# A change to a kernel

A Trainium2 kernel in Tile. Each change is traced through the code before it is run; then its result is given, and at the end why.

## The inputs

From the reference program:

~~~python
D_MODEL = 1024
BATCH = 1
SEQ = 256
DEPTH = 2
N_EVEN = (DEPTH + 1) // 2
N_ODD = DEPTH // 2
DN_ALPHA = (2.0 * DEPTH) ** 0.25
DN_BETA = (8.0 * DEPTH) ** -0.25
LN_EPS = 1e-5
NEG = -1e30
Q_BLOCK = 128
GM_WIDTH = D_MODEL // 2
GM_GROUPS = 4
GM_GROUP_DIM = GM_WIDTH // GM_GROUPS
GM_CHUNK = 128
MLA_HEADS = 8
MLA_NOPE = 64
MLA_ROPE = 32
MLA_V = 64
MLA_Q_RANK = D_MODEL // 4
MLA_KV_RANK = D_MODEL // 8
ROPE_BASE = 10000.0
AB_IN = 2 * GM_WIDTH + MLA_Q_RANK + MLA_KV_RANK + MLA_ROPE
AB_MIX = GM_WIDTH + MLA_HEADS * MLA_V
AB_SPLITS = (GM_WIDTH, 2 * GM_WIDTH, 2 * GM_WIDTH + MLA_Q_RANK,
             2 * GM_WIDTH + MLA_Q_RANK + MLA_KV_RANK)
NSA_HEADS = 16
NSA_GROUPS = 2
NSA_HPG = NSA_HEADS // NSA_GROUPS
NSA_DH = 64
NSA_CMP_LEN = 32
NSA_CMP_STRIDE = 16
NSA_CMP_HIDDEN = 256
NSA_SEL_LEN = 64
NSA_TOPK = 8
NSA_SEL_QBLOCK = 64
NSA_WINDOW = 512
NSA_BRANCHES = 3
NSA_KV = NSA_GROUPS * NSA_DH
C_MIX = NSA_HEADS * NSA_DH
NSA_FORCE = 1e4
MOE_GROUPS = 4
~~~

The reference program's inputs, by name, type and shape:

~~~text
x: float32 [1, 256, 1024]
positions: int32 [1, 256]
ab_w_in: float32 [1, 1024, 1440]
ab_gm_ln_g: float32 [1, 512]
ab_gm_ln_b: float32 [1, 512]
ab_gm_ws: float32 [1, 4, 128, 128]
ab_gm_bs: float32 [1, 4, 128]
ab_mla_q_norm: float32 [1, 256]
ab_mla_kv_norm: float32 [1, 128]
ab_mla_w_uq: float32 [1, 256, 768]
ab_mla_w_uk: float32 [1, 128, 512]
ab_mla_w_uv: float32 [1, 128, 512]
ab_w_o: float32 [1, 1024, 1024]
c_w_in: float32 [1, 1024, 1840]
c_cmp_pos: float32 [1, 2, 32, 64]
c_w_ck1: float32 [1, 2048, 256]
c_w_ck2: float32 [1, 256, 64]
c_w_cv1: float32 [1, 2048, 256]
c_w_cv2: float32 [1, 256, 64]
c_gate_b: float32 [1, 48]
c_w_o: float32 [1, 1024, 1024]
moe_w_rg: float32 [2, 1024, 4]
moe_b_rg: float32 [2, 4]
moe_w_re: float32 [2, 1024, 32]
moe_b_re: float32 [2, 32]
moe_w_gate: float32 [2, 32, 1024, 256]
moe_w_up: float32 [2, 32, 1024, 256]
moe_w_down: float32 [2, 32, 256, 1024]
ln1_g: float32 [2, 1024]
ln1_b: float32 [2, 1024]
ln2_g: float32 [2, 1024]
ln2_b: float32 [2, 1024]
~~~

## The kernel

This version passes the check below. Parts that the changes do not touch are left out, as marked.

~~~python
import math
from contextlib import ExitStack
from functools import partial
import numpy as np
import concourse.bass as bass
import concourse.tile as tile
from concourse import mybir
from concourse.masks import make_identity
F32 = mybir.dt.float32
F32R = mybir.dt.float32r
BF16 = mybir.dt.bfloat16
I32 = mybir.dt.int32
AF = mybir.ActivationFunctionType
ALU = mybir.AluOpType
AX = mybir.AxisListType.X
PSUM = bass.MemoryType.PSUM
SEQ, D = 256, 1024
ALPHA = float(4.0 ** 0.25)
EPS = 1e-5
NEG = -1e30
KC = D // 128
HEADS0, NOPE, ROPE = 8, 64, 32
SCALE0 = float((NOPE + ROPE) ** -0.5)
SCALE1 = 0.125
NBLK = 15
GELU_A = math.sqrt(0.044715)
GELU_B = math.sqrt(2.0 / math.pi)
NQ = 8
NR = 40
RING = 21
BUFS = (4, 4)
SM = (14, 5)
# ... lines 33 to 38 stand in the diff
         + [(f"WO{i}", 2048) for i in range(4)],
         [("KVC", 2048), ("NAT0", 1216), ("NAT1", 1472), ("KSW", 2048), ("CK0", 2048), ("CK1", 2048), ("CV0", 2048),
          ("CV1", 2048)] + [(f"Q{i}", 2048) for i in range(4)] + [(f"WO{i}", 2048) for i in range(4)])
ORDER = ("A0 P xTl P P A1 P V0 V1 U0 P U1 P xTh yTh P X P qT UQ UKV Z kT Y SG WO1 P yTl P P M M M WO3 P WO2 M  "
         "M M WO0 M M M P M M M P M P M P M M",
         "NAT1 P P NAT0 P KSW xTl xTh P P KVC P Q0 P P X Z P QA Y Q1 P P P CK0 CK1 CV1 CV0 Q2 P P QB Q3 M P M  "
         "M WO0 P M P M M WO2 M M P WO1 M WO3 M M P M M P M M M M M")
WARM = (4, 0)
W1 = (7, 0)
AUTO = (6, 7)
PV = (1,)
WP = ()
POOL = ((1, 3), (9, 10))
PLAN = dict(p=[-4.8, 1.9, 5.2, 7.3, 10.0, 15.9, 18.9, 24.2, 28.5, 36.3, 40.5, 46.0], spl=2.6, pq=0.65,
            nat=8.5, blk=[6.0, 15.5], cmp=[15.1, 17.1], key=10.2,
            net=[20.0, 20.4, 22.1, 22.5, 24.6, 25.1, 26.5], qe=2.4,
            cm=[[29.1, 30.3, 31.3, 32.3], [54.8, 55.7, 55.8, 58.4]],
            b=[22.2, 28.0, 35.7, 43.1, 50.6, 57.9, 63.5, 73.7], s=[-1.7, 0.0, 1.5], hi=1.1, ex=1.1, we=2.3,
# ... lines 57 to 71 stand in the diff
        for n in range(NBLK):
# ... lines 73 to 78 stand in the diff
    c[:, C_FRQ] = np.tile(freq, 8)
    for r in (0, 64):
        c[r:r + 32, C_FRQ + 1] = 0.25
        c[r:r + 32, C_FRQ + 2] = math.pi / 2
        c[r:r + 64, C_FRQ + 3] = 1.0
        c[r + 32:r + 48, C_FRQ + 3] = -1.0
    mask = np.where(p[:, None] >= p[None, :], 0.0, NEG)
    return c, np.concatenate([p[:, None] < p[None, :], mask], 1).astype(np.float32)
class Ring:
    def __init__(self, pool, nc, size):
        self.pool, self.nc = pool, nc
        self.items, self.tiles, self.at = [], {}, 0
        self.places = list(range(size))
    def add(self, key, src=None, cols=2048, dtype=F32):
        self.items.append((key, src, cols, dtype))
    def pump(self, upto=None):
        while self.at < len(self.items) and self.places and (upto is None or self.at < upto):
            key, src, cols, dtype = self.items[self.at]
            place = self.places.pop(0)
            t = self.pool.tile([128, 2048], dtype, name=f"ring{self.at}", tag=f"ring{place}", bufs=1)
# ... lines 99 to 104 left out
    def renew(self, key, dtype):
        place = self.tiles[key][1]
        self.renewed = getattr(self, "renewed", 0) + 1
        t = self.pool.tile([128, 2048], dtype, name=f"renewed{self.renewed}", tag=f"ring{place}", bufs=1)
        self.tiles[key] = (t, place)
    def free(self, *keys):
        self.places += [self.tiles[key][1] for key in keys]
        self.pump()
def trunk(ctx, tc, a, out):
    nc = tc.nc
    consts = ctx.enter_context(tc.tile_pool(name="consts", bufs=1))
    ringp = ctx.enter_context(tc.tile_pool(name="ring", bufs=1))
    work = ctx.enter_context(tc.tile_pool(name="work", bufs=1))
    psum = ctx.enter_context(tc.tile_pool(name="psum", bufs=1, space=PSUM))
    V, S, G, T = nc.vector, nc.scalar, nc.gpsimd, nc.tensor
    cnt = [0]
    def nm(p):
        cnt[0] += 1
        return f"{p}_{cnt[0]}"
    def w4(dt=F32):
        return work.tile([128, 1024], dt, name=nm("w4"), tag="w4", bufs=2)
    def p2(dt=F32):
        return work.tile([128, 512], dt, name=nm("p2"), tag="p2", bufs=BUFS[0])
# ... lines 128 to 131 left out
    def sm(n):
        size = 18 if n <= 18 else 64
        return work.tile([128, size], F32, name=nm("sm"), tag=f"s{size}", bufs={18: SM[0], 64: SM[1]}[size])[:, :n]
    def k1(dt=F32):
        return work.tile([128, 256], dt, name=nm("k1"), tag="k1", bufs=BUFS[1])
    def ps(tag):
        bufs = {"A": 2, "S": 2, "T": 2, "O": 1, "C": 1}[tag]
        return psum.tile([128, 512], F32, name=nm("ps" + tag), tag=tag, bufs=bufs)
    def mm(o, lhsT, rhs, start, stop):
        T.matmul(o, lhsT, rhs, start=start, stop=stop, skip_group_check=True)
    x = consts.tile([128, 2, D], F32, name="x")
    cst = consts.tile([128, C_END], F32, name="cst")
    tri = k1()
    posi = k1(I32)[:, 0:128]
# ... lines 146 to 150 left out
    ring = Ring(ringp, nc, RING)
    m0, m1, moe = a["m0"], a["m1"], a["moe"]
    pairs = [0, 0]
    def add(layer, names):
        slots = {n: (i, c) for i, (n, c) in enumerate(SLOTS[layer])}
        pre = 0
        for e in names.split():
# ... lines 158 to 165 left out
            elif e in slots:
                i, c = slots[e]
# ... lines 168 to 170 left out
        add_moe(layer, pre, 12 * len(QUADS[layer]))
        ring.add(("R", layer))
    def add_moe(l, lo, hi):
        for i in range(lo, hi):
            q = QUADS[l][i // 12]
            ring.add((l, q, i % 12), moe[l, q, i % 12])
    for l in range(2):
        add(l, ORDER[l])
    def load_router(l):
        wr[0] = work.tile([128, KC, NR], F32, name=f"wr{l}", tag="wr", bufs=1)
        nc.sync.dma_start(wr[0], a["wr"][l].rearrange("p (k n) -> p k n", k=KC))
    def first_loads():
# ... lines 183 to 189 left out
        dma(cst, a["cst"])
# ... lines 191 to 197 left out
    ident = consts.tile([128, 128], F32, name="ident")
# ... lines 199 to 207 left out
    def first_constants():
        make_identity(nc, ident)
        V.tensor_copy(idb, ident)
    def more_constants():
# ... lines 212 to 216 left out
        V.tensor_scalar(aident, ident, ALPHA, None, op0=ALU.mult)
        V.tensor_copy(maskb, tri[:, 128:256])
        V.tensor_copy(trib, tri[:, 0:128])
    def bcast_rows(o, row, n):
        for i in range(n):
            mm(o[:, i * 128:(i + 1) * 128], ident[:, row + i:row + i + 1].to_broadcast([128, 128]), vec, i == 0, True)
    def rsqrt(v, eps, scale=None):
        n = v.shape[-1]
        t, r = sm(n), sm(n)
        if scale is None:
            V.tensor_scalar(t, v, eps, None, op0=ALU.add)
        else:
            V.tensor_scalar(t, v, scale, eps, op0=ALU.mult, op1=ALU.add)
        G.tensor_tensor(r, t, mhalf[:, :n], op=ALU.pow)
        return r
    HALF = [slice(0, 512), slice(512, 1024)]
    turns = [0]
    def split(src, n, small=False, sub=None):
        if small:
            w = []
            turns[0] += 1
            for h in range(n // 512):
                w.append([quarter(small - 1, turns[0] % 2 * 2 + i) for i in range(2)] if h else (p2(F32R), p2(F32R)))
                evac_split(*w[h], src[:, HALF[h]])
# ... lines 241 to 244 left out
        S.activation(hi, src, AF.Copy)
        (sub or V).tensor_tensor(lo, src, hi.bitcast(F32), op=ALU.subtract)
        return key, (hi, lo)
    def evac_split(hi, lo, src):
        S.activation(hi, src, AF.Copy)
        V.tensor_tensor(lo, src, hi.bitcast(F32), op=ALU.subtract)
# ... lines 251 to 254 left out
    def transpose_x(h, l, t, f):
        p = ps("T")
        for i in range(4):
            k = 4 * f + i
            T.transpose(p[:, i * 128:(i + 1) * 128], x[:, t, k * 128:(k + 1) * 128], ident)
        sl = (slice(None), slice(4 * f, 4 * f + 4), slice(t * 128, (t + 1) * 128))
        p = p.rearrange("p (k n) -> p k n", k=4)
        S.activation(h[sl], p, AF.Copy)
        return lambda: V.tensor_tensor(l[sl], p, h[sl].bitcast(F32), op=ALU.subtract)
    def warm(n, tag="T"):
        if n == 0:
            return
        p = ps(tag)
# ... lines 268 to 272 left out
    class Fill:
# ... lines 274 to 283 left out
        def rest(self):
# ... lines 285 to 287 left out
    class Splits:
# ... lines 289 to 294 left out
        def ahead(self):
            if self.at < len(self.parts):
                key, c0, n, last = self.parts[self.at]
                self.ready.append(split(ring.get(key)[:, c0:c0 + n], n, self.layer + 1 if self.at in self.small else 0, G if self.at in self.pool else V))
                if last:
                    ring.free(key)
# ... lines 301 to 306 left out
        def done(self):
            key = self.out.pop(0)
            if key is not None:
                ring.free(key)
    def gelu2(o, src, n, shape=None):
        b, c = p2()[:, :n], p2()[:, :n]
        S.activation(b, src, AF.Square, scale=GELU_A)
        V.scalar_tensor_tensor(c, b, 1.0, src, op0=ALU.add, op1=ALU.mult)
        S.activation(b, c, AF.Tanh, scale=GELU_B)
# ... lines 316 to 319 left out
    def stats(src, st=None):
        if st is None:
            st = sm(12).rearrange("p (h s) -> p h s", h=2)
            for h in range(2):
                V.bn_stats(st[:, h], src[h])
        mv = sm(2)
        V.bn_aggr(mv, st)
        return mv[:, 0:1], rsqrt(mv[:, 1:2], EPS)
    def gain_bias(l):
        o = ring.get(("R", l))
        for i in range(4):
            p = ps("T")
            bcast_rows(p, 32 * l + 16 + 4 * i, 4)
            S.activation(o[:, 512 * i:512 * i + 512], p, AF.Copy)
        return o[:, 0:1024], o[:, 1024:2048]
    def router_prep(l):
        w = wr[0]
        g, b = [col[:, P_LN + 16 * l + 8 * j:P_LN + 16 * l + 8 * j + 8, None].to_broadcast([128, KC, NR]) for j in range(2)]
        t = p2()
        wb, sums = t[:, 0:KC * NR].rearrange("p (k n) -> p k n", k=KC), t[:, KC * NR:(KC + 2) * NR]
        G.tensor_tensor(wb, w, b, op=ALU.mult)
        G.tensor_tensor(w, w, g, op=ALU.mult)
        for i, v in enumerate((wb, w)):
            V.tensor_reduce(sums[:, i * NR:(i + 1) * NR], v.rearrange("p k n -> p n k"), axis=AX, op=ALU.add)
        p = ps("C")
        mm(p[:, 0:2 * NR], oneh.to_broadcast([128, 128]), sums, True, False)
        mm(p[:, 0:NR], ident[:, V_RB + l:V_RB + l + 1].to_broadcast([128, 128]), vec[:, 0:NR], False, True)
        r = work.tile([128, 2, NR], F32, name=nm("rb"), tag="rb", bufs=2)
# ... lines 348 to 354 left out
    def project(l):
        acc = [[ps("A"), ps("A")], [ps("S"), ps("S")]]
        ks = WO_ORDER[l]
        ws = Splits([((f"WO{k // 2}", l), k % 2 * 1024, 1024, k ^ 1 in ks[:j]) for j, k in enumerate(ks)], 1, SMALL, layer=l)
        ys = [y_parts(l, k) for k in range(KC)]
        held = []
        def products(t, i):
            k = ks[i]
            if i == 0:
                for h in range(2):
                    mm(acc[t][h], aident, x[:, t, HALF[h]], True, False)
            y = [part[:, t * 128:(t + 1) * 128] for part in ys[k]]
            for h in range(2):
                w = held[i][h] if i in SMALL else [part[:, HALF[h]] for part in held[i]]
                mm3(acc[t][h], y, w, False, i == KC - 1)
# ... lines 370 to 376 left out
        return acc, step, products
    def close_mixer(l, rb, acc, step, products):
        nn, nm_ = [], []
        def raw(t):
            for h in range(2):
                S.activation(x[:, t, HALF[h]], acc[t][h], AF.Copy)
            return x[:, t], *stats(acc[t])
        def affine(h, of):
            p = ps("T")
            bcast_rows(p, 32 * l + 8 * of + 4 * h, 4)
            for t in range(2):
                xs = x[:, t, HALF[h]]
                V.tensor_tensor(xs, xs, p, op=(ALU.mult, ALU.add)[of])
        affines = [partial(affine, h, of) for h in range(2) for of in range(2)]
        def normalise(t):
            n, mean, r = nn[t]
            nmr = sm(1)
            V.scalar_tensor_tensor(nmr, mean, -1.0, r, op0=ALU.mult, op1=ALU.mult)
            nm_.append(nmr)
            for h in range(2):
                S.activation(n[:, HALF[h]], n[:, HALF[h]], AF.Identity, bias=nmr, scale=r)
        def scaled(t, o):
            r, nmr = nn[t][2], nm_[t]
            lb, lg = sm(NR), sm(NR)
# ... lines 401 to 403 left out
        for j in range(AUTO[l], KC):
# ... lines 405 to 408 left out
        products(1, KC - LAG)
        o0 = logits(l, xt)
        for i in range(KC - LAG + 1, KC):
            products(1, i)
        ring.free(*[(k, l) for k in (("yTh", "yTl"), ("QA", "QB"))[l]], ("X", l))
        w32 = work.tile([128, 2, 32], F32, name=nm("w32"), tag="w32", bufs=1)
        lg0 = scaled(0, o0)
        nn.append(raw(1))
        acc2 = [[ps("A"), ps("A")], [ps("S"), ps("S")]]
        for h in range(2):
            mm(acc2[0][h], zerob, idb[:, None, :].to_broadcast([128, 4, 128]), True, False)
        warm(2)
        xt = transposed(nn[1][0], True)
        selb = work.tile([128, 2, 32], BF16, name=nm("selb"), tag="selb", bufs=1)
        weights0 = route(lg0, 0, selb, w32)
        normalise(1)
        o1 = logits(l, xt)
        for h in range(2):
# ... lines 427 to 433 stand in the diff
        warm(W1[1])
        c = P_LN + 16 * l
        xg = halves_of(w4())
        gain = col[:, c:c + 8], col[:, c + 8:c + 16]
        second = pick(dd, xg, gain)
        def rest():
# ... lines 440 to 446 stand in the diff
        for i, (t, h) in enumerate(steps):
            for t1, h1 in steps[begun:i + ahead]:
                V.scalar_tensor_tensor(x[:, t1, HALF[h1]], acc[t1][h1], mr[t1][0], g[:, HALF[h1]], op0=ALU.subtract, op1=ALU.mult)
            begun = max(begun, i + ahead)
            if i == 0:
                mean, r = mr[1]
                rest, nmr = x[:, 1, HALF[1]], sm(1)
                V.scalar_tensor_tensor(nmr, mean, -1.0, r, op0=ALU.mult, op1=ALU.mult)
                S.activation(rest, acc[1][1], AF.Identity, bias=nmr, scale=r)
                G.tensor_tensor(rest, rest, g[:, HALF[1]], op=ALU.mult)
                G.tensor_tensor(rest, rest, b[:, HALF[1]], op=ALU.add)
            V.scalar_tensor_tensor(x[:, t, HALF[h]], x[:, t, HALF[h]], mr[t][1], b[:, HALF[h]], op0=ALU.mult, op1=ALU.add)
            after(t, h)
        after(1, 1)
    def rotary():
        cs = k1()
        ang, rr, rk_, pf, pr = [t[:, i:i + 128] for t in (p2(), p2()) for i in (0, 128, 256)][:5]
        G.tensor_copy(pf, posi)
        G.tensor_scalar(ang, pf, cst[:, C_FRQ:C_FRQ + 1], None, op0=ALU.mult)
        G.tensor_scalar(rr, ang, 1.0 / (2 * math.pi), cst[:, C_FRQ + 1:C_FRQ + 2], op0=ALU.mult, op1=ALU.add)
        G.tensor_scalar(rk_, rr, 12582912.0, None, op0=ALU.add)
        G.tensor_scalar(rr, rk_, 12582912.0, None, op0=ALU.subtract)
        c1 = 6.28125
        c2 = float((np.array([2 * math.pi - c1], np.float32).view(np.uint32) & np.uint32(0xFFFFF000)).view(np.float32)[0])
        c3 = float(np.float32(2 * math.pi - c1 - c2))
# ... lines 472 to 474 left out
        G.tensor_scalar(rk_, ang, cst[:, C_FRQ + 2:C_FRQ + 3], 3.1415925, op0=ALU.add, op1=ALU.min)
        G.tensor_scalar(rr, rk_, -3.1415925, None, op0=ALU.max)
        G.memset(cs[:64], 1.0)
        def sine():
            for h in range(2):
                r = slice(64 * h, 64 * h + 64)
                S.activation(cs[64:128, 128 * h:128 * h + 128], rr[r], AF.Sin, scale=cst[r, C_FRQ + 3:C_FRQ + 4])
        return cs, sine
    def natural_rotary(cs):
        pt = ps("T")
        for t in range(2):
            T.transpose(pt[:, t * 128:(t + 1) * 128], cs[:, t * 128:(t + 1) * 128], ident)
        csn = k1()
        S.activation(csn, pt[:, :256], AF.Copy)
        return csn
    def mixer0():
        def halves(keys, width, depth=1):
            return Splits([(key, f * 2 * width, 2 * width, f == 1) for key in keys for f in range(2)], depth)
        def natural(ws, width, o):
            for i in range(4):
                w = ws.next()
                for t in range(2):
                    for kk in range(2):
                        k = 2 * i + kk
                        mm3(o[t][:, :width], (xh[:, k, t * 128:(t + 1) * 128], xl[:, k, t * 128:(t + 1) * 128]),
                            (w[0][:, kk * width:(kk + 1) * width], w[1][:, kk * width:(kk + 1) * width]), k == 0, k == KC - 1)
                    yield
                ws.done()
        pa = [ps("S"), ps("S")]
        with tc.manual_schedule():
            first_loads()
            xh = ring.get(("xTh", 0)).rearrange("p (k n) -> p k n", k=KC)
            xl = ring.get(("xTl", 0)).rearrange("p (k n) -> p k n", k=KC)
# ... lines 508 to 523 left out
        sc = w4()
        cqT = sc[:, 0:512].rearrange("p (k n) -> p k n", k=2)
        ckvT = sc[:, 512:768]
        g2 = w4().rearrange("p (t n) -> p t n", t=2)
# ... lines 528 to 536 left out
        for g in range(4):
            G.affine_select(ws[:, g], ws[:, g], pattern=[[1, 128]], compare_op=ALU.is_ge, fill=0.0, base=0,
                            channel_multiplier=-1)
        def gated():
            pv = [ps("A"), ps("A")]
# ... lines 542 to 547 left out
            pu = [ps("A"), ps("A")]
            for i in range(4):
                w = wu.next()
                for kk in range(2):
                    k = 2 * i + kk
                    for g in range(4):
# ... lines 554 to 558 left out
                        mm(o, wlo, xh[:, k], False, k == KC - 1)
                wu.done()
                if i < 2:
                    t = i
                    st, mv = sm(6), sm(2)
# ... lines 564 to 566 left out
                    V.scalar_tensor_tensor(g2[:, t], g2[:, t], mv[:, 0:1], sg[:, 0:512], op0=ALU.subtract, op1=ALU.mult)
                    V.scalar_tensor_tensor(g2[:, t], g2[:, t], r, sg[:, 512:1024], op0=ALU.mult, op1=ALU.add)
                yield
            ring.free(("xTh", 0), ("xTl", 0), "SG")
            for b in range(2):
                gelu2(ug[:, 2 * b:2 * b + 2].rearrange("p g n -> p (g n)"), pu[b], 512)
            for t in range(2):
                p = ps("C")
# ... lines 575 to 577 left out
                y = p2().rearrange("p (g n) -> p g n", g=4)
                n = slice(t * 128, (t + 1) * 128)
                V.scalar_tensor_tensor(y, p.rearrange("p (g n) -> p g n", g=4), 0.5, ug[:, :, n], op0=ALU.mult, op1=ALU.mult)
                evac_split(yh[:, 0:4, n], yl[:, 0:4, n], y)
# ... lines 582 to 584 left out
        for t in range(2):
            ss = sm(2)
            c = ug_[:, HALF[t]]
            S.activation(c[:, 0:256], pa[t][:, 0:256], AF.Square, scale=1.0 / 16.0, accum_out=ss[:, 0:1])
            S.activation(c[:, 256:384], pa[t][:, 256:384], AF.Square, scale=float(128 ** -0.5), accum_out=ss[:, 1:2])
# ... lines 590 to 593 left out
        for t in range(2):
            c, r = cl[t]
            G.memset(c[:, 384:448], 0.0)
            tmp = sm(64)
            ct, sn = csn[:, t * 128 + 64:t * 128 + 96], csn[:, t * 128 + 96:t * 128 + 128]
            V.tensor_tensor(tmp[:, 0:32], pa[t][:, 384:416], ct, op=ALU.mult)
# ... lines 600 to 607 left out
        for t in range(2):
            p = ps("T")
            for i in range(4):
                T.transpose(p[:, i * 128:(i + 1) * 128], cl[t][0][:, i * 128:(i + 1) * 128], ident)
            pt.append(p)
        rb = router_prep(0)
        for t in range(2):
            n = slice(t * 128, (t + 1) * 128)
            p = pt[t]
            for k in range(2):
                S.activation(cqT[:, k, n], p[:, k * 128:(k + 1) * 128], AF.Copy, scale=col[:, P_QN + k:P_QN + k + 1])
# ... lines 619 to 621 left out
        def qk_heads(hp):
            p = ps("S")
# ... lines 624 to 628 left out
            p = ps("C")
            mm(p[:, 0:256], ukv[:, hp * 128:(hp + 1) * 128], ckvT, True, True)
            for j in range(2):
                S.activation(kT[:64, 2 * hp + j], p[64 * j:64 * j + 64, 0:256], AF.Copy)
        def scores(hp):
            sx = [ps("S"), ps("S")]
# ... lines 635 to 641 left out
            pr, mx, nb, su, r = [quarter(0, hp % 2 * 2 + t) for t in range(2)], sm(4), sm(4), sm(4), sm(4)
            for t in range(2):
                w, e = 128 * (t + 1), slice(2 * t, 2 * t + 2)
                V.tensor_reduce(mx[:, e], sx[t][:, 0:2 * w].rearrange("p (h n) -> p h n", h=2), axis=AX, op=ALU.max)
                V.tensor_scalar(nb[:, e], mx[:, e], -SCALE0, None, op0=ALU.mult)
                for j in range(2):
                    S.activation(pr[t][:, j * w:(j + 1) * w], sx[t][:, j * w:(j + 1) * w], AF.Exp,
                                 bias=nb[:, 2 * t + j:2 * t + j + 1], scale=SCALE0, accum_out=su[:, 2 * t + j:2 * t + j + 1])
# ... lines 650 to 657 left out
            for j in range(2):
                p = ps("T")
                T.transpose(p[:, 0:128], pr[0][:, j * 128:(j + 1) * 128], ident)
                T.transpose(p[:, 128:256], pr[1][:, j * 256:j * 256 + 128], ident)
                T.transpose(p[:, 256:384], pr[1][:, j * 256 + 128:j * 256 + 256], ident)
                t = quarter(0, 6 + j)
                (S.activation(t[:, :384], p[:, :384], AF.Copy) if j == 0 else V.tensor_copy(t[:, :384], p[:, :384]))
                tt.append(t)
            yield
            o = ps("O")
# ... lines 668 to 672 left out
            evac_split(yh[:, 4 + hp], yl[:, 4 + hp], o[:, :256])
        yh, yl = [ring.get((n, 0)).rearrange("p (k n) -> p k n", k=KC) for n in ("yTh", "yTl")]
        for t in range(2):
            p = ps("S")
            mm(p, ckvT[:, t * 128:(t + 1) * 128], ukv[:, 512:1024], True, True)
            S.activation(vS[:, t], p, AF.Copy)
# ... lines 679 to 700 left out
    def open_mixer1(acc, g, b, mr):
# ... lines 702 to 711 left out
        pn = [ps("C"), ps("O")]
# ... lines 713 to 722 left out
        late = []
# ... lines 724 to 746 left out
    def mixer1(xh, xl, pn):
# ... lines 748 to 754 left out
        out, part = {}, {}
# ... lines 756 to 827 left out
        def gelu_1():
            t = p2()
            tmp["b"], tmp["c"] = t[:, 0:120], t[:, 120:240]
            S.activation(tmp["b"], tmp["pg"][:, 0:120], AF.Square, scale=GELU_A)
        def gelu_2():
            V.scalar_tensor_tensor(tmp["c"], tmp["b"], 1.0, tmp["pg"][:, 0:120], op0=ALU.add, op1=ALU.mult)
            S.activation(tmp["b"], tmp["c"], AF.Tanh, scale=GELU_B)
        def gelu_3():
            gk, gr, th, src = p2(), p2(), tmp["b"], tmp["pg"]
# ... lines 837 to 842 left out
        kcs = work.tile([128, 64], F32R, name="kcs", tag="kcs", bufs=1).rearrange("p (a g n) -> p a g n", a=2, g=2)
        cmask = cst[:, C_CMP:C_CMP + 32].rearrange("p (t n) -> p t n", t=2)
        nk = work.tile([128, 2, 16], F32, name="nk", tag="nk", bufs=1)
        def cleared():
            zz = sm(64)
# ... lines 848 to 850 left out
        def second():
            pk2 = tmp["pk2"] = ps("C")
# ... lines 853 to 857 left out
        def compressed_kv():
            pk2, kf, vcc = tmp["pk2"], sm(30), sm(64)
            V.tensor_scalar(kf[0:64], pk2[0:64, 0:30], 0.5, None, op0=ALU.mult)
            S.activation(vcc[0:120], pk2[0:120, 64:128], AF.Copy)
            kfv = kf[0:64].rearrange("p (g n) -> p g n", g=2)
            for r in range(2):
                rows = slice(r * 64, r * 64 + 64)
                V.tensor_copy(kcs[rows, 0, :, 0:15], kfv)
                V.tensor_tensor(kcs[rows, 1, :, 0:15], kfv, kcs[0:64, 0, :, 0:15].bitcast(F32), op=ALU.subtract)
            V.tensor_tensor(vb, vcc[0:120, None, :].to_broadcast([120, 8, 64]),
                            cst[0:120, C_BLK:C_BLK + 8, None].to_broadcast([120, 8, 64]), op=ALU.mult)
            ring.free(("NAT1", 1))
        cm, cts = {}, {}
        def cmp_scores(hb):
            pcm = ps("C").rearrange("p (t b n) -> p t b n", t=2, b=8, n=32)
# ... lines 873 to 877 left out
        def cmp_exp(hb):
            pcm = cm[hb]
            e = cm[hb] = p2()[:, 0:240].rearrange("p (t b n) -> p t b n", t=2, b=8)
            ef = e.rearrange("p t b n -> p (t b) n")
            mx = sm(16)
# ... lines 883 to 885 left out
            V.tensor_reduce(mx, ef, axis=AX, op=ALU.max)
            V.tensor_tensor(ef, ef, mx[:, :, None].to_broadcast([128, 16, 15]), op=ALU.subtract)
            S.activation(ef, ef, AF.Exp)
        def cmp_weigh(hb):
            e = cm[hb]
            ef = e.rearrange("p t b n -> p (t b) n")
            su, fac = sm(16), sm(16)
            V.tensor_reduce(su, ef, axis=AX, op=ALU.add)
# ... lines 894 to 901 left out
        def cmp_turn(hb):
            p = ps("C")
            for t in range(2):
                T.transpose(p[0:120, t * 128:(t + 1) * 128], cm[hb][:, t].rearrange("p b n -> p (b n)"), ident)
            ct = cts[hb] = k1()
            S.activation(ct[0:120], p[0:120, 0:256], AF.Copy)
        UNITS = ((0, 0, (0, 1)), (4, 1, (0,)), (6, 1, (1,)))
        sx, pr, fc, pt, oc = {}, {}, {}, {}, {}
        def scores(c, u):
            hb, ci = divmod(c, 4)
            _, t, gs = UNITS[u]
            if u == 0:
                fc[c] = sm(8), sm(8), sm(8), sm(8)
            sx[c, u] = ps("S")
            w, n = 128 * (t + 1), 2 * len(gs)
            sv = sx[c, u].rearrange("p (g b n) -> p g b n", g=len(gs), b=2)
            for i, g in enumerate(gs):
# ... lines 919 to 922 left out
        def highest(c, u):
            i0, t, gs = UNITS[u]
            n = 2 * len(gs)
            V.tensor_reduce(fc[c][0][:, i0:i0 + n], sx[c, u].rearrange("p (a n) -> p a n", a=n), axis=AX, op=ALU.max, negate=True)
        def exps(c, u):
            i0, t, gs = UNITS[u]
# ... lines 929 to 932 left out
            for i in range(2 * len(gs)):
                S.activation(p[:, i * w:(i + 1) * w], sx[c, u][:, i * w:(i + 1) * w], AF.Exp, bias=nb[:, i0 + i:i0 + i + 1],
                             accum_out=su[:, i0 + i:i0 + i + 1])
        def weigh(c, u):
            i0, t, gs = UNITS[u]
            n, w = 2 * len(gs), 128 * (t + 1)
# ... lines 939 to 942 left out
            V.tensor_tensor(fac[:, e].rearrange("p (g b) -> p g b", b=2), rs[:, e].rearrange("p (g b) -> p g b", b=2),
                            gv[:, t, 1:3, gs[0]:gs[-1] + 1, c].rearrange("p b g -> p g b"), op=ALU.mult)
# ... lines 945 to 950 left out
        def turn(c, j):
            g, b = divmod(j, 2)
            p = pt[c, j] = ps("T")
            T.transpose(p[:, 0:128], pr[c, 0][:, (2 * g + b) * 128:(2 * g + b + 1) * 128], ident)
            T.transpose(p[:, 128:256], pr[c, 1 + g][:, b * 256:b * 256 + 128], ident)
            T.transpose(p[:, 256:384], pr[c, 1 + g][:, b * 256 + 128:b * 256 + 256], ident)
        def turned(c, j):
            p = pt[c, j]
            t = pt[c, j] = quarter(1, 6 + j) if j < 2 else spare[:, 512 * j - 1024:512 * j - 512]
            (V.tensor_copy if j in PV else lambda o, i: S.activation(o, i, AF.Copy))(t[:, :384], p[:, :384])
        def apply(c, j):
            g, b = divmod(j, 2)
            if j == 0:
                oc[c] = ps("O")
# ... lines 965 to 972 left out
        def mixed(c):
            evac_split(*y_parts(1, c), oc[c][:, 0:256])
# ... lines 975 to 988 left out
        for f, t in zip((hidden, gathered, gelu_1, gelu_2, gelu_3, second, compressed_kv), Z["net"]):
# ... lines 990 to 993 left out
        for c in range(8):
            at(Z["p"][4 + c] + Z["qe"], queries, c)
            b = Z["b"][c]
            for u in range(3):
# ... lines 998 to 1000 left out
                at(t + Z["ex"], exps, c, u)
# ... lines 1002 to 1012 left out
        ring.free(("Y", 1), ("Z", 1))
        ring.renew(("X", 1), F32R)
    iota0, iota1 = cst[:, C_IOTA:C_IOTA + 32], cst[:, C_IOTA + 1:C_IOTA + 33]
    def bc(v, *shape):
        return v.to_broadcast([128, *shape])
    def transposed(n, act=False):
        xt = w4().rearrange("p (k n) -> p k n", k=KC)
        for f in range(2):
            p = ps("T")
            for i in range(4):
                k = 4 * f + i
                T.transpose(p[:, i * 128:(i + 1) * 128], n[:, k * 128:(k + 1) * 128], ident)
            dst = xt[:, 4 * f:4 * f + 4].rearrange("p k n -> p (k n)")
            (S.activation(dst, p, AF.Copy) if act or f == 0 else V.tensor_copy(dst, p))
        return xt
    def logits(l, xt):
        o = ps("C")[:, 0:NR]
        for k in range(KC):
            mm(o, xt[:, k], wr[0][:, k], k == 0, k == KC - 1)
        return o
    def route(o, t, selb, w32):
        buf = work.tile([128, 192], F32, name=nm("rt"), tag="rt", bufs=2)
        at = [0]
# ... lines 1036 to 1038 left out
        ix = work.tile([128, 16], mybir.dt.uint32, name=nm("ix"), tag="ix", bufs=2)
# ... lines 1040 to 1043 left out
        V.tensor_tensor(ne, iota0[:, 0:4], bc(ix[:, 0:1], 4), op=ALU.not_equal)
        V.scalar_tensor_tensor(em.rearrange("p (g e) -> p g e", g=4), bc(ne[:, :, None], 4, 8), NEG,
# ... lines 1046 to 1049 left out
        V.tensor_tensor(oh, bc(iota0[:, None, :], 2, 32), bc(ix[:, 8:10, None], 2, 32), op=ALU.is_equal)
        V.tensor_tensor(selb[:, t], oh[:, 0], oh[:, 1], op=ALU.add)
        def weights():
            at[0] = 117
            ng, ge, gs, d, p12, w = b(1), b(4), b(1), b(1), b(2), b(32)
            V.tensor_scalar(ng, gm[:, 0:1], -1.0, None, op0=ALU.mult)
            S.activation(ge, o[:, 0:4], AF.Exp, bias=ng, accum_out=gs)
            V.tensor_tensor(d, em8[:, 1:2], em8[:, 0:1], op=ALU.subtract)
            S.activation(d, d, AF.Exp)
            den = b(1)
            V.scalar_tensor_tensor(den, d, 1.0, gs, op0=ALU.add, op1=ALU.mult)
            V.reciprocal(den, den)
            V.tensor_scalar(p12[:, 0:1], den, 0.5, None, op0=ALU.mult)
            V.scalar_tensor_tensor(p12[:, 1:2], den, 0.5, d, op0=ALU.mult, op1=ALU.mult)
# ... lines 1064 to 1072 stand in the diff
        mm(p[:, 0:32], trib, selb[:, 0], False, False)
        mm(p[:, 32:64], trib, selb[:, 1], False, True)
# ... lines 1075 to 1105 stand in the diff
    def places(q, rt, base, new=None):
        dd = (new or p2)()
        rk = rt[0][:, :, 4 * q:4 * q + 4, None]
        if isinstance(base, float):
            at = C_IOTA + 1 - int(base)
            V.tensor_tensor(dd[:, 0:256].rearrange("p (t e s) -> p t e s", t=2, e=4), rk.to_broadcast([128, 2, 4, 32]),
                            cst[:, None, None, at:at + 32].to_broadcast([128, 2, 4, 32]), op=ALU.is_equal)
            return dd
        for t in range(2):
            V.scalar_tensor_tensor(dd[:, t * 128:(t + 1) * 128].rearrange("p (e s) -> p e s", e=4),
                                   rk[:, t].to_broadcast([128, 4, 32]), base,
                                   iota1[:, None, :].to_broadcast([128, 4, 32]), op0=ALU.add, op1=ALU.is_equal)
        return dd
    def pick(d, xg, gain=None):
        def half(f):
            p = [ps("T")] * 2 if gain is None else [ps("T"), ps("T")]
            for i in range(4):
                k = 4 * f + i
                for t in range(2):
                    mm(p[i // 2][:, i * 128:(i + 1) * 128], x[:, t, k * 128:(k + 1) * 128], d[:, t * 128:(t + 1) * 128], t == 0, t == 1)
            dst = xg[f]
            if gain is None:
                (S.activation(dst, p[0], AF.Copy) if f == 0 else V.tensor_copy(dst, p[0]))
                return
            for i in range(4):
                k = 4 * f + i
                n = slice(i * 128, (i + 1) * 128)
                if i // 2:
                    V.tensor_scalar(dst[:, n], p[1][:, n], gain[0][:, k:k + 1], gain[1][:, k:k + 1], op0=ALU.mult, op1=ALU.add)
                else:
# ... lines 1136 to 1142 stand in the diff
        p = ps(tr)
        for t in range(2):
# ... lines 1145 to 1163 stand in the diff
                late[0].pop(0)()
                if k == KC - 1:
                    late[0].pop(0)()
            slot = ring.get((l, q, k))
            for (xg, _, _), p in zip(gs, hp):
# ... lines 1169 to 1176 stand in the diff
            gs = [late[1]()]
        hs = []
        for (_, _, wsl), p in zip(gs, hp):
            e = p2()
            e, h = e[:, 0:256], e[:, 256:512]
            S.activation(e, p[:, 0:256], AF.Tanh, scale=0.5)
            V.scalar_tensor_tensor(e, e, 1.0, p[:, 0:256], op0=ALU.add, op1=ALU.mult)
            V.scalar_tensor_tensor(h, e, wsl, p[:, 256:512], op0=ALU.mult, op1=ALU.mult)
            hs.append((e, h))
        res = nxt() if nxt is not None else None
        hts = []
        for ht, h in hs:
            p = ps(tr)
            for f in range(2):
                T.transpose(p[:, f * 128:(f + 1) * 128], h[:, f * 128:(f + 1) * 128], ident)
            S.activation(ht, p[:, 0:256], AF.Copy)
            hts.append(ht)
        halves_ = [(0, 512, (8, 9)), (512, 1024, (10, 11))]
        if q == QUADS[l][-1]:
            halves_[1:] = [(512, 768, (10,)), (768, 1024, (11,))]
        st = [sm(18).rearrange("p (h s) -> p h s", h=3) for _ in range(2)] if last else None
        mr = []
        for i, (c0, c1, slots) in enumerate(halves_):
            yp, n = [ps("T")[:, :c1 - c0] for _ in gs], c1 - c0
            for f in range(2):
                slot = ring.get((l, q, slots[f % len(slots)]))
                for p, ht in zip(yp, hts):
# ... lines 1204 to 1210 stand in the diff
                    y = p2(F32R)
                    y = y[:, 0:256], y[:, 256:512]
                    evac_split(*y, p[:, c - c0:c - c0 + 256])
                    for part in y:
                        for t in range(2):
                            mm(acc[t][c // 512][:, c % 512:c % 512 + 256], dt[:, t * 128:(t + 1) * 128], part, False, False)
            if last:
                for t in range(2):
                    V.bn_stats(st[t][:, i], acc[t][c0 // 512][:, c0 % 512:c0 % 512 + n])
        if last:
            return [stats(None, s) for s in st]
# ... lines 1222 to 1231 stand in the diff
                    for h in range(2):
                        mm(acc[t][h], aident, x[:, t, HALF[h]], False, False)
            if i == 1 and l == 0:
# ... lines 1235 to 1241 stand in the diff
    for l in range(2):
        p = project(l)
        for j in range(AUTO[l]):
            p[1](j)
        with tc.manual_schedule():
            m = close_mixer(l, *m, *p)
        acc, gb, gs, rb1 = moe_layer(l, *m)
# ... lines 1249 to 1255 stand in the diff
                ln2(acc, *gb, mr, lambda t, h: nc.sync.dma_start(o[:, t, HALF[h]], x[:, t, HALF[h]]), 2)
                return
            m = open_mixer1(acc, *gb, mr)
        mixer1(*m)
        m = (rb1,)
def pack(i):
    z = lambda *s: np.zeros(s, np.float32)
    f = lambda k: np.asarray(i[k])
    def rows(w):
        return w.reshape(-1, 128, w.shape[-1]).transpose(1, 0, 2)
    m0 = z(12, 128, 2048)
    w = f("ab_w_in")[0]
    u, v, a = rows(w[:, 0:512]), rows(w[:, 512:1024]), rows(w[:, 1024:1440])
    for s in range(2):
# ... lines 1270 to 1273 left out
    m0[4] = np.concatenate([uq, uq[..., 80:96], uq[..., 64:80]], -1).reshape(128, -1)
# ... lines 1275 to 1282 left out
    m1[0] = np.stack([kc, vc], 1).reshape(128, -1)
    nat = np.concatenate([vs, vw, rows(w[:, 1792:1840])], -1)
# ... lines 1285 to 1287 left out
    m1[3] = np.stack([ks, kw], 1).reshape(128, -1)
# ... lines 1289 to 1294 left out
    moe = np.empty((2, NQ, 12, 128, 2048), np.float32)
    gu = moe[:, :, 0:8].reshape(2, NQ, 8, 128, 4, 2, 256)
    for j, k in enumerate(("moe_w_gate", "moe_w_up")):
        gu[..., j, :] = f(k).reshape(2, NQ, 4, 8, 128, 256).transpose(0, 1, 3, 4, 2, 5)
    moe[:, :, 0:8] = gu.reshape(2, NQ, 8, 128, 2048)
    dn = f("moe_w_down").reshape(2, NQ, 4, 2, 128, 2, 512).transpose(0, 1, 5, 3, 4, 2, 6)
    moe[:, :, 8:12] = dn.reshape(2, NQ, 4, 128, 2048)
    for l in range(2):
        q = QUADS[l][-1]
        dn = f("moe_w_down")[l, 4 * q:4 * q + 4, :, 512:].reshape(4, 2, 128, 2, 256)
        moe[l, q, 10:12] = dn.transpose(3, 2, 0, 1, 4).reshape(2, 128, 2048)
# ... lines 1306 to 1317 left out
    col[:, P_QN:P_QN + 2] = f("ab_mla_q_norm")[0].reshape(2, 128).T
    col[:, P_KVN] = f("ab_mla_kv_norm")[0]
    col[:, P_POS:P_POS + 32] = f("c_cmp_pos")[0].reshape(2, 16, 2, 64).transpose(2, 3, 0, 1).reshape(128, 32)
    for l in range(2):
        for j, k in enumerate(("ln1_g", "ln1_b")):
            c = P_LN + 16 * l + 8 * j
            col[:, c:c + 8] = f(k)[l].reshape(8, 128).T
    cst, tri = constants()
# ... lines 1326 to 1328 left out
    return {"x": f("x"), "pos": f("positions"), "m0": m0, "m1": m1, "moe": moe, "vec": vec, "col": col,
            "wr": np.ascontiguousarray(wr).reshape(2, 128, KC * NR), "cst": cst, "tri": tri}
def kernel(**inputs):
    import concourse.bacc as _bacc
    from concourse.bass_utils import run_bass_kernel_spmd as _run
    arrays = {f"in_{k}": np.ascontiguousarray(v) for k, v in pack(inputs).items()}
# ... lines 1335 to 1337 left out
    out = nc.dram_tensor("out", (1, SEQ, D), F32, kind="ExternalOutput").ap()
# ... lines 1339 to 1342 left out
~~~

## The check

Each version is built for the chip and then run in the instruction-level simulator with its race detector on. The run must end, and the outputs must be finite and agree with the reference within bounds. A version can fail by a data race, a semaphore race, a deadlock, NaN or inf, wrong values, a read of memory that it has not written, or a refusal by the build. The simulator fills memory that was never written with NaN and refuses most reads of bytes that still belong to an earlier tile. Tile gives a tile its slot at its first write; tiles of one tag take their slots in the order in which the code first writes them, while other ready work may be reordered; a deadlock over slots is found when the kernel is built.

## Change 1, to the kernel above

~~~diff
--- before.py
+++ after.py
@@ -33,6 +33,7 @@
 STATIC_CHUNKS = ([1, 1, 1, 1, 1, 1, 1, 1], [1, 1, 1, 1, 1, 1, 2, 2])
 QUADS = ([0, 1, 2, 3, 4, 5, 6, 7], [0, 4, 6, 7, 1, 2, 5, 3])
 LAG = 2
+OVERFLOW_AT = 6
 W3 = (7, 6)
 SMALL = (0, 2, 4, 6)
 SLOTS = ([("A0", 1664), ("A1", 1664), ("V0", 2048), ("V1", 2048), ("UQ", 2048), ("UKV", 1536), ("U0", 2048), ("U1", 2048)]
@@ -57,15 +58,15 @@
             t=[5.0, 5.3, 6.6, 8.4], cp=0.4, av=1.0, ca=10.1, ev=10.8,
             dt=[0, 2.9, 0, 5.7, 0.0, -0.7, 0.1, 0.9])
 WO_ORDER = ([4, 5, 6, 0, 1, 2, 3, 7], [0, 1, 2, 3, 4, 5, 6, 7])
-C_IOTA, C_THR, C_SEL, C_CMP, C_BLK, C_FRQ, C_END = np.cumsum(
-    [0, 65, 7, 30, 32, 8, 4]).tolist()
+C_IOTA, C_THR, C_SEL, C_CMP, C_BLK, C_FRQ, C_CAP, C_END = np.cumsum(
+    [0, 65, 7, 30, 32, 8, 4, 16]).tolist()
 V_GMG, V_GMB, V_GMS, V_RB, V_GATE = 64, 68, 72, 76, 78
 P_QN, P_KVN, P_POS, P_LN, P_END = 0, 2, 3, 35, 67
 def constants():
     c = np.zeros((128, C_END), np.float32)
     p = np.arange(128)
     c[:, C_IOTA:C_IOTA + 65] = np.arange(65)
-    c[:, C_THR:C_THR + 7] = 32.0 * np.arange(1, 8)
+    c[:, C_THR:C_THR + 7] = 32.0 * np.arange(7)
     for m in range(30):
         c[:, C_SEL + m] = (p % 32) == m
     for t in range(2):
@@ -73,6 +74,8 @@
             c[:, C_CMP + t * 16 + n] = (t * 128 + p) >= 16 * n + 31
     for b in range(8):
         c[:, C_BLK + b] = 0.5 * ((p // NBLK) == b)
+    for l in range(2):
+        c[:, C_CAP + 8 * l:C_CAP + 8 * l + 8] = 32.0 * np.array(STATIC_CHUNKS[l])
     half = ROPE // 2
     freq = np.exp(np.float32(-math.log(10000.0)) * np.arange(half, dtype=np.float32)
                   / np.float32(half)).astype(np.float32)
@@ -427,7 +430,7 @@
             mm(acc2[1][h], zerob, idb[:, None, :].to_broadcast([128, 4, 128]), True, False)
         warm(W1[0])
         weights1 = route(scaled(1, o1), 1, selb, w32)
-        rk, ct, counts = rank(selb)
+        rk, ct, counts = rank(l, selb)
         rt = rk, w32, ct
         dd = places(0, rt, 0.0, k1)
         counts()
@@ -440,7 +443,7 @@
             weights0()
             weights1()
             return (xg, *back(0, rt, dd, "O"))
-        return rt, acc2, (xg, [second] + affines, rest, (weights0, weights1), gain)
+        return rt, acc2, (xg, [second] + affines, rest)
     def ln2(acc, g, b, mr, after, ahead=1):
         steps = [(0, 0), (0, 1), (1, 0)]
         begun = 0
@@ -1064,9 +1067,9 @@
             V.tensor_scalar(w, oh[:, 0], p12[:, 0:1], None, op0=ALU.mult)
             V.scalar_tensor_tensor(w32[:, t], oh[:, 1], p12[:, 1:2], w, op0=ALU.mult, op1=ALU.add)
         return weights
-    def rank(selb):
+    def rank(l, selb):
         rk = work.tile([128, 2, 32], F32, name=nm("rk"), tag="rk", bufs=1)
-        ct = work.tile([128, 8], I32, name=nm("ct"), tag="ct", bufs=1)
+        ct = work.tile([128, 1], I32, name=nm("ct"), tag="ct", bufs=1)
         p = ps("T")
         mm(p[:, 32:64], oneb, selb[:, 0], True, False)
         mm(p[:, 64:96], oneb, selb[:, 0], False, False)
@@ -1075,31 +1078,66 @@
         mm(p[:, 64:96], oneb, selb[:, 1], False, True)
         V.scalar_tensor_tensor(rk, p[:, 0:64].rearrange("p (t e) -> p t e", t=2), 1.0, selb, op0=ALU.add, op1=ALU.mult)
         def counts():
-            with nc.allow_low_precision("counts"):
-                V.tensor_reduce(ct, p[:, 64:96].rearrange("p (q e) -> p q e", q=8), axis=AX, op=ALU.max)
+            most, over = sm(17), sm(7)
+            V.tensor_reduce(most[:, 0:8], p[:, 64:96].rearrange("p (q e) -> p q e", q=8), axis=AX, op=ALU.max)
+            V.tensor_tensor(most[:, 8:16], most[:, 0:8], cst[:, C_CAP + 8 * l:C_CAP + 8 * l + 8], op=ALU.subtract)
+            V.tensor_reduce(most[:, 16:17], most[:, 8:16], axis=AX, op=ALU.max)
+            V.tensor_tensor(over, bc(most[:, 16:17], 7), cst[:, C_THR:C_THR + 7], op=ALU.is_gt)
+            with nc.allow_low_precision("chunks"):
+                V.tensor_reduce(ct, over, axis=AX, op=ALU.add)
         return rk, ct, counts
-    def overflow(l, q, rt, acc, before=(), gain=None):
-        n0 = STATIC_CHUNKS[l][q]
-        ct = rt[2]
-        count = nc.values_load(ct[0:1, q:q + 1], min_val=0, max_val=SEQ,
-                               skip_runtime_bounds_check_because="the tokens of one expert")
-        with tc.If(count > 32 * n0):
-            for f in before:
-                f()
-            base = work.tile([128, 1], F32, name=nm("base"), tag="base", bufs=1)
-            V.memset(base, -32.0 * n0)
-            cf, ex = sm(1), sm(7)
-            nx = work.tile([128, 1], I32, name=nm("nx"), tag="nx", bufs=1)
-            V.tensor_copy(cf, ct[:, q:q + 1])
-            V.tensor_tensor(ex, bc(cf, 7), cst[:, C_THR:C_THR + 7], op=ALU.is_gt)
-            with nc.allow_low_precision("chunks"):
-                V.tensor_reduce(nx, ex, axis=AX, op=ALU.add)
-            n = nc.values_load(nx[0:1, 0:1], min_val=0, max_val=7,
-                               skip_runtime_bounds_check_because="a sum of seven zeros and ones")
-            with tc.For_i(n0, n + 1):
-                g = gather(q, rt, base, "O", gain)
-                experts(l, q, [g], acc, False, False, "O")
+    def overflow(l, rt, acc):
+        n = nc.values_load(rt[2][0:1, 0:1], min_val=0, max_val=7,
+                           skip_runtime_bounds_check_because="a sum of seven zeros and ones")
+        with tc.If(n > 0):
+            base = work.tile([128, 2], F32, name=nm("base"), tag="base", bufs=1)
+            for i in range(2):
+                V.memset(base[:, i:i + 1], -32.0 * (i + 1))
+            with tc.For_i(0, n), tc.manual_schedule():
+                for q in range(4):
+                    i = STATIC_CHUNKS[l][q] - 1
+                    more(l, q, gather(q, rt, base[:, i:i + 1], "O"), acc)
                 V.tensor_scalar(base, base, -32.0, None, op0=ALU.add)
+    def more(l, q, g, acc):
+        xg, dt, wsl = g
+        def piece(k, j):
+            w = p2()
+            nc.sync.dma_start(w, moe[l, q, k][:, j * 512:(j + 1) * 512])
+            return w
+        p = ps("C")
+        for k in range(KC):
+            for j in range(4):
+                mm(p[32 * j:32 * j + 32], xg[k // 4][:, k % 4 * 128 + 32 * j:k % 4 * 128 + 32 * j + 32], piece(k, j),
+                   k == 0, k == KC - 1)
+        e = p2()
+        e, h = e[:, 0:256], e[:, 256:512]
+        S.activation(e, p[:, 0:256], AF.Tanh, scale=0.5)
+        V.scalar_tensor_tensor(e, e, 1.0, p[:, 0:256], op0=ALU.add, op1=ALU.mult)
+        V.scalar_tensor_tensor(h, e, wsl, p[:, 256:512], op0=ALU.mult, op1=ALU.mult)
+        p = ps("T")
+        for f in range(2):
+            T.transpose(p[:, f * 128:(f + 1) * 128], h[:, f * 128:(f + 1) * 128], ident)
+        ht = p2()[:, 0:256]
+        S.activation(ht, p[:, 0:256], AF.Copy)
+        for c0 in (0, 512):
+            yp = ps("T")
+            for f in range(2):
+                for j in range(4):
+                    hf = ht[:, f * 128 + 32 * j:f * 128 + 32 * j + 32]
+                    o = yp[32 * j:32 * j + 32]
+                    if c0 and q == QUADS[l][-1]:
+                        for i in range(2):
+                            mm(o[:, i * 256:(i + 1) * 256], hf, piece(10 + i, j)[:, f * 256:(f + 1) * 256],
+                               f == 0 and i == 0, f == 1)
+                    else:
+                        mm(o, hf, piece((8, 10)[c0 // 512] + f, j), f == 0, f == 1)
+            for c in range(c0, c0 + 512, 256):
+                y = p2(F32R)
+                y = y[:, 0:256], y[:, 256:512]
+                evac_split(*y, yp[:, c - c0:c - c0 + 256])
+                for part in y:
+                    for t in range(2):
+                        mm(acc[t][c // 512][:, c % 512:c % 512 + 256], dt[:, t * 128:(t + 1) * 128], part, False, False)
     def gathers(l, rt, q):
         n = STATIC_CHUNKS[l][q]
         return [gather(q, rt, -32.0 * c, "O" if n == 1 else "T") for c in range(n)]
@@ -1136,7 +1174,7 @@
                     S.activation(dst[:, n], p[0][:, n], AF.Identity, scale=gain[0][:, k:k + 1], bias=gain[1][:, k:k + 1])
         half(0)
         return lambda: half(1)
-    def back(q, rt, dd, tr):
+    def back(q, rt, dd, tr, new=k1):
         d, dw = dd[:, 0:256], (p2() if dd.shape[1] == 256 else dd[:, 256:512])[:, 0:256]
         V.tensor_tensor(dw.rearrange("p (t e s) -> p t e s", t=2, e=4), d.rearrange("p (t e s) -> p t e s", t=2, e=4),
                         rt[1][:, :, 4 * q:4 * q + 4, None].to_broadcast([128, 2, 4, 32]), op=ALU.mult)
@@ -1145,19 +1183,20 @@
             T.transpose(p[:, t * 128:(t + 1) * 128], d[:, t * 128:(t + 1) * 128], ident)
         for t in range(2):
             mm(p[:, 256:257], dw[:, t * 128:(t + 1) * 128], oneh, t == 0, t == 1)
-        dt = k1(F32R)
+        dt = new(F32R)
         S.activation(dt, p[:, 0:256], AF.Copy)
         wsl = work.tile([128, 1], F32, name=nm("wsl"), tag="wsl", bufs=4)
         V.tensor_copy(wsl, p[:, 256:257])
         return dt, wsl
     def halves_of(t):
         return t[:, HALF[0]], t[:, HALF[1]]
-    def gather(q, rt, base, tr, gain=None):
+    def gather(q, rt, base, tr):
         dd = places(q, rt, base)
-        xg = halves_of(w4()) if isinstance(base, float) else (p2(), p2())
-        pick(dd, xg, gain)()
-        return xg, *back(q, rt, dd, tr)
-    def experts(l, q, gs, acc, last, stream, tr, nxt=None, late=None):
+        often = isinstance(base, float)
+        xg = halves_of(w4()) if often else (p2(), p2())
+        pick(dd, xg)()
+        return xg, *back(q, rt, dd, tr, k1 if often else lambda dt: p2(dt)[:, 0:256])
+    def experts(l, q, gs, acc, last, tr, nxt=None, late=None):
         hp = [ps("CO"[i]) for i in range(len(gs))]
         for k in range(KC):
             if late and k >= KC // 2:
@@ -1169,8 +1208,7 @@
                 for j in range(4):
                     mm(p[32 * j:32 * j + 32], xg[k // 4][:, k % 4 * 128 + 32 * j:k % 4 * 128 + 32 * j + 32],
                        slot[:, j * 512:(j + 1) * 512], k == 0, k == KC - 1)
-            if stream:
-                ring.free((l, q, k))
+            ring.free((l, q, k))
             if last:
                 warm(WARM[0], "O")
         if late:
@@ -1204,7 +1242,7 @@
                     for j in range(4):
                         c = j * 512 + (f * n if n < 512 else 0)
                         mm(p[32 * j:32 * j + 32], ht[:, f * 128 + 32 * j:f * 128 + 32 * j + 32], slot[:, c:c + n], f == 0, f == 1)
-                if stream and (f or len(slots) == 2):
+                if f or len(slots) == 2:
                     ring.free((l, q, slots[f % len(slots)]))
             for p, (_, dt, _) in zip(yp, gs):
                 for c in range(c0, c1, 256):
@@ -1222,10 +1260,11 @@
         return res
     def moe_layer(l, rt, acc, begun):
         rb = None
-        gs, late = [(begun[0], None, None)], begun[1:3]
+        gs, late = [(begun[0], None, None)], begun[1:]
         for i, q in enumerate(QUADS[l][:-1]):
-            overflow(l, q, rt, acc, *(() if i else begun[3:]))
-            gs = experts(l, q, gs, acc, False, True, "O" if STATIC_CHUNKS[l][q] == 1 else "T",
+            if i == OVERFLOW_AT:
+                overflow(l, rt, acc)
+            gs = experts(l, q, gs, acc, False, "O" if STATIC_CHUNKS[l][q] == 1 else "T",
                          lambda: gathers(l, rt, QUADS[l][i + 1]), None if i else late)
             if i == 0:
                 for t in range(2):
@@ -1235,7 +1274,6 @@
                 load_router(1)
             if i == 2 and l == 0:
                 rb = router_prep(1)
-        overflow(l, QUADS[l][-1], rt, acc)
         return acc, gain_bias(l), gs, rb
     o = out.rearrange("b (t p) d -> p (b t) d", p=128)
     m = mixer0()
@@ -1249,7 +1287,7 @@
         tc.no_sync_barrier()
         with tc.manual_schedule():
             q = QUADS[l][-1]
-            mr = experts(l, q, gs, acc, True, True, "O" if STATIC_CHUNKS[l][q] == 1 else "T")
+            mr = experts(l, q, gs, acc, True, "O" if STATIC_CHUNKS[l][q] == 1 else "T")
         tc.no_sync_barrier()
         with tc.manual_schedule():
             if l == 1:
~~~

### Trace

1. The hunks in order.
- `OVERFLOW_AT = 6` is a new constant.
- `C_CAP` adds 16 columns to `cst`. `C_THR` now holds 0, 32, ..., 192.
- The capacities are filled with `32.0 * STATIC_CHUNKS[l]`.
- `rank(l, selb)` takes the layer. The `close_mixer` tuple drops the weights pair and `gain`.
- `ct` shrinks from [128,8] to [128,1]. `counts` uses two tiles of tag s18.
- `overflow` becomes one `If` per layer with a `For_i` over `q in range(4)`. `base` is [128,2].
- `more` is new: tag p2 for weight pieces, `e`, `ht` and `y`; PSUM tags C and T, plus `acc`.
- `back` takes `new`; `gather` loses `gain`; `experts` loses `stream`.
- `moe_layer` calls `overflow` once, and the final call is removed.

2. Constants. Do the offsets agree? The list has eight entries, `[0, 65, 7, 30, 32, 8, 4, 16]`, for eight names. `C_CAP` is 146 and `C_END` is 162. The write at `C_CAP + 8*l` covers 146..153 and then 154..161, exactly the new columns. Growth is 64 bytes per partition in `cst`, small enough to skip a sum. The printed uses of `C_THR` are all in the overflow count. These columns are written by `constants()` and loaded by `dma(cst, a["cst"])` before any read.

3. `counts`. `most[:, 0:8]` gets the maximum over four experts for each of eight quads, 8:16 the excess, and 16:17 the maximum excess. Every column is written before it is read. For 32 tokens in a one-chunk quad the excess is 0, `0 > 0` is false, and n = 0. For 33 it is 1, one threshold is passed, and n = 1. For 256 it is 224, seven thresholds from 0 to 192 are passed, and n = 7, matching `max_val=7`. The int32 sum is inside `nc.allow_low_precision`. The first reduce reads one PSUM tensor and the later vector operations read SBUF, so the operands are legal.

4. Slots of s18 under the manual order. Could `sm(17)` and `sm(7)` find all 14 slots held? The statistics taken up to that point are two `mv`, two `rsqrt` results and two `nmr`, with a few temporaries, and their readers are already issued. Both new tiles lose their last reader inside `counts`. No held tile depends on a later instruction to free either of them.

5. Tuple and signatures. `begun[1:]` is `([second] + affines, rest)`. `late[0].pop(0)` acts on the list and `late[1]()` calls `rest`. `rest` runs `weights0()` and `weights1()` in the first expert pass, so `w32` is complete long before i = 6. Both `experts` calls match the shorter signature. Only streamed calls remain, so the unconditional `ring.free` releases each slot once.

6. Placement. `QUADS[l][:-1]` has seven entries, i = 0..6, so `i == OVERFLOW_AT` is met once per layer. At that point `gs` was built by pass i = 5: one w4 tile, one k1 `dt`, one `wsl` (q is 6 in layer 0 and 5 in layer 1, one chunk each). Its p2 `dd` was last read in `back`. `acc` is open and receives `start=False` additions. `x` has had its gain and bias applied by the late affines, so `pick(dd, xg)` without `gain` reads the right rows.

7. Slots of p2 in `more`, four in all. Can a piece starve? `gather` takes `dd`, `xg[0]`, `xg[1]` and `dt`: four slots. `dw` is `dd[:, 256:512]` because `dd.shape[1]` is 512. The last reader of `dd` is the matmul of `dw` into column 256, issued before the first piece. Piece (0,0) takes that slot, its matmul reads it, and piece (0,1) reuses it. Slots come from the free pool, so a held `xg` does not block the cycling one. After k = 3 `xg[0]` is free, after k = 7 `xg[1]` too. Then `e`, `ht`, pieces and `y` never need more than three beside `dt`. The slots turn over without a cycle.

8. PSUM in `more`. `gather` uses O and T, the hidden product C, the transposes and output T. Do the starts erase each other? In `p[32*j:...]` each j owns one quadrant, and the Trainium skill's PSUM page gives the zero region as the bank times the quadrants written. For the split last quad the order is f, j, i: (f=0, i=0) starts, (f=0, i=1) finds its bits clear and overwrites, and f = 1 adds. Nothing is lost.

9. Weight indices. The ordinary layout from `pack` is half, f, partition, expert, column, so slots 8+f and 10+f match `(8, 10)[c0 // 512] + f`. The last quad is packed as i, partition, expert, f, 256, matching `piece(10 + i, j)[:, f*256:(f+1)*256]`. Each DMA moves [128,512] fp32 from `moe[l, q, k]`, in bounds at j = 3: 1536..2048. The matmul reading a piece depends on that DMA, and Tile supplies the wait.

10. `base`. Column 0 starts at -32 and column 1 at -64. On the first trip a one-chunk quad selects ranks 33..64, since `iota1` runs 1..32. The decrement stands after the q loop and inside `For_i`, so trip two uses -64. A quad with no overflow gets an all-zero selector and adds zero.

11. Coverage. Does the loop visit every quad the count covers? The count takes all eight; `for q in range(4)` visits 0..3. Quads 4..7, experts 16..31, never get a second chance. In both layers quads 0..3 have one chunk, so no `gather` reads column 1 of `base`. If an expert in 16..31 exceeded its static room, its surplus tokens would be dropped and finite wrong values would follow.

12. Is that branch entered? The static passes still cover one chunk everywhere and two for quads 6 and 7 of layer 1. The mean load is 256*2/32 = 16 tokens per expert, and the uneven `STATIC_CHUNKS` look fitted to the routing of the checked input. With n = 0 both the `If` and the missing quads are inert. The inputs' routing is not printed, so this stays a possible fault, not a certain one.

13. Weighing. The build side closes: slots, operands, names and indices hold. The riskiest new access is the p2 piece stream beside a held `dt`, closed by the `dd` release before the first piece. The remaining risk is `range(4)`, which would give wrong values only when experts 16..31 overflow. The forecast is a pass, with wrong values as the alternative.

Verdict before the run: it passes the check (chance of passing: 64 in 100).

### Result

The version deadlocked.

~~~text
DeadlockException: Deadlock detected!
Tile wsl_272_2144 (needed by I-2093, BassTileConditionalBlock from kernel.py::1092) is waiting for a slot of tag 'wsl' of pool 'work' (bufs=4); only 1 of that tag's slots is held (by wsl_256_2026), but this control-flow block can't start until as many are free as its body uses.
Tile ring131_2994 (needed by I-2995, InstDMACopy from kernel.py::103) is waiting for a slot of tag 'ring1' of pool 'ring' (bufs=1); all of that tag's slots are held by ring110_1821.
Tile ring132_3000 (needed by I-3001, InstDMACopy from kernel.py::103) is waiting for a slot of tag 'ring20' of pool 'ring' (bufs=1); all of that tag's slots are held by ring111_1827.
Tile ring133_3006 (needed by I-3007, InstDMACopy from kernel.py::103) is waiting for a slot of tag 'ring3' of pool 'ring' (bufs=1); all of that tag's slots are held by ring112_1833.
Tile ring135_3017 (needed by I-3018, InstDMACopy from kernel.py::103) is waiting for a slot of tag 'ring18' of pool 'ring' (bufs=1); all of that tag's slots are held by ring114_1845.
Tile ring138_3033 (needed by I-3034, InstDMACopy from kernel.py::103) is waiting for a slot of tag 'ring13' of pool 'ring' (bufs=1); all of that tag's slots are held by ring117_1920.
Tile ring140_3086 (needed by I-3087, InstDMACopy from kernel.py::103) is waiting for a slot of tag 'ring14' of pool 'ring' (bufs=1); all of that tag's slots are held by ring119_1947.
If the tiles on a line above must be live at the same time, raise bufs= for their tag or give some of them another tag.
  line 1377, in kernel: with tile.TileContext(nc) as tc, ExitStack() as ctx:
~~~

## Trying a fix

The message's first line says that block I-2093 waits for `wsl` slots: one of four is held, by `wsl_256_2026`, and the block starts only when as many are free as its body uses. `for q in range(4)` traces four `gather` calls, so `back` makes four `wsl` tiles and the body evidently counts all four. The held one belongs to `gs`, built during pass i = 5 and read only after the block, by the i = 6 `experts` call. That call also frees ring slots, so the ring lines follow from the stall. Merging four gathers into one block set this off. The body's scales need slots that `gs` does not hold. The idle `s18` tag supplies them without new SBUF; raising `bufs` would cost space.

~~~diff
--- before.py
+++ after.py
@@ -1186,5 +1186,5 @@
         dt = new(F32R)
         S.activation(dt, p[:, 0:256], AF.Copy)
-        wsl = work.tile([128, 1], F32, name=nm("wsl"), tag="wsl", bufs=4)
+        wsl = work.tile([128, 1], F32, name=nm("wsl"), tag="wsl", bufs=4) if new is k1 else sm(1)
         V.tensor_copy(wsl, p[:, 256:257])
         return dt, wsl
~~~

Static gathers keep `wsl`; the four overflow gathers take at most four of fourteen `s18` slots, and no printed statistic stays live across the block. The waiting `gs` holds only `w4`, `k1` and `wsl`, none of them now used by the body. No SBUF is added. Two risks remain: a hidden slot cycle among the `p2` pieces, and `range(4)`, which drops surplus tokens of quads 4 to 7 if the checked routing overflows there. A pass is likelier. Chance of passing: 80 in 100.

The patched version passed the check.

The run confirms that the block can start once its scales leave `wsl`; the patched version was not run on a chip. The patch cures the fault: the body's four tiles come from `s18`, which `gs` does not hold. The whole change stays, but overflow scales now share slots with the statistics. `range(4)` still skips quads 4 to 7 and should be mended; the pass does not show that the overflow loop ran.

## Why change 1 failed

Reuse inside the body comes too late. Before the change each overflow block called `gather` once and wrote one `wsl`. With at most two held by `gs`, a slot remained.

On a chip. The build stops while the instructions are being ordered, so no program exists and nothing reaches a chip.

The trace in hindsight. Step 7 went wrong by omission. It examined p2 alone and reasoned "Slots come from the free pool", as if rotation inside the body were enough; it never asked what the block needs free at entry. Step 6 had the missing fact, one `wsl` in `gs` across the call, yet step 13 closed with "slots, operands, names and indices hold". No step counted the body's `wsl` tiles. The change had already moved `dt` off k1 for this path through `new`, and left `wsl` on the shared tag.

The second fault, in steps 11 and 12, is real in the code: quads 4 to 7 are never visited. The patched version still has it and passed, so the checked inputs did not expose it.

To carry over. When several small conditional blocks are merged into one, count for every tag the tiles that the new body uses, taking `bufs` where the count is larger (the patched body writes far more than four p2 tiles with four slots), and compare that with `bufs` less the tiles that the body does not use and that are held across the block by readers that come after it. Rotation within the body does not meet the block's entry condition.
